# A change to a kernel

A Trainium2 kernel in raw Bass. Each change is traced through the code before it is run; then its result is given, and at the end why.

## The inputs

From the reference program:

~~~python
D_MODEL = 1024
BATCH = 1
SEQ = 512
DEPTH = 1
N_META = 16
BLOCK_Q = 128
EPS = 1e-6
NEG_INF = -1e30
SSM_WIDTH = D_MODEL // 2
SSM_GROUP = 16
SSM_GROUPS = SSM_WIDTH // SSM_GROUP
SSM_STATE = 64
DT_MIN = 1e-3
DT_MAX = 1e-1
ATT_HEADS = 4
QK_DIM = 64
V_DIM = 2 * QK_DIM
ATT_WIDTH = ATT_HEADS * V_DIM
QK_COLS = ATT_HEADS * 2 * QK_DIM
IN_COLS = SSM_WIDTH + 2 * QK_COLS + ATT_WIDTH + 2 * D_MODEL
SPLITS = (SSM_WIDTH,
          SSM_WIDTH + QK_COLS,
          SSM_WIDTH + 2 * QK_COLS,
          SSM_WIDTH + 2 * QK_COLS + ATT_WIDTH,
          SSM_WIDTH + 2 * QK_COLS + ATT_WIDTH + D_MODEL)
D_FF = ((8 * D_MODEL // 3 + 127) // 128) * 128
CONV_W = 3
DEPTH_2 = 2
GLA_HEADS = 4
GLA_DK = D_MODEL // 2 // GLA_HEADS
GLA_DV = D_MODEL // GLA_HEADS
GLA_GATE_RANK = 16
GLA_TAU = 16.0
GLA_CHUNK = 64
NSA_HEADS = 16
NSA_GROUPS = 4
NSA_HPG = NSA_HEADS // NSA_GROUPS
NSA_HEAD_DIM = D_MODEL // NSA_HEADS
CMP_BLOCK = 32
CMP_STRIDE = 16
CMP_HIDDEN = 256
SLC_BLOCK = 64
def setup_inputs(seed=0):
    out = dict(first_inputs(seed))
    for name, value in second_inputs(seed + 1).items():
        if name != "x":
            out[name + "_2"] = value
    return out
def setup_inputs(seed=0):
    import zlib
    import numpy as np
    out = dict(_drawn_inputs(seed))
    spreads = {}
    factors = {'ssm_a_re': 200.0,
     'ssm_glu_b': 8.0,
     'conv_b': 3.193,
     'gla_norm_g_2': 3.464,
     'nsa_cmp_pe_2': 3.792,
     'ssm_a_im': 10.739,
     'ssm_log_dt': 2.73,
     'ssm_b_re': 11.721,
     'ssm_b_im': 19.061,
     'ssm_c_re': 11.363,
     'ssm_c_im': 14.065}
    for name, (base, spread) in spreads.items():
        noise = np.random.default_rng([zlib.crc32(name.encode()), seed]).standard_normal(out[name].shape)
        drawn = base * np.exp(spread * noise) if base else spread * noise
        out[name] = __import__('jax').numpy.asarray(drawn.astype(out[name].dtype))
    for name, factor in factors.items():
        out[name] = (out[name] * factor).astype(out[name].dtype)
    return out
~~~

## The kernel

This version passes the check below. Parts that the changes do not touch are left out, as marked.

~~~python
# ... lines 1 to 4 stand in the diff
from concourse import mybir
F32 = mybir.dt.float32
I32 = mybir.dt.int32
U32 = mybir.dt.uint32
F32R = mybir.dt.float32r
ALU = mybir.AluOpType
ACT = mybir.ActivationFunctionType
AX = mybir.AxisListType
P = 128
D = 1024
KD = D // P
SEQ = 512
META = 16
T1 = SEQ + META
HALF = T1 // 2
TT = SEQ // P
# ... lines 21 to 24 left out
PAIRS = 16
C8 = 8
NB8 = T1 // C8
# ... lines 28 to 30 left out
GH = 4
NH = 16
# ... lines 33 to 43 left out
def constants():
# ... lines 45 to 90 left out
    def places(d, names):
        at, out = 0, {}
# ... lines 93 to 109 left out
        self.parts, self.target, self.total = [], [], [0] * RING
# ... lines 111 to 138 left out
class Split:
    def __init__(self, W, nc, ws, slabs, sizes, hi_done, lo_done, read_by):
        self.W, self.nc, self.ws, self.slabs, self.sizes = W, nc, ws, slabs, sizes
        self.hi_done, self.lo_done, self.read_by, self.slots = hi_done, lo_done, read_by, ws.shape[1]
    def part(self, q, y):
# ... lines 144 to 149 left out
    def lo(self, dve, q):
        dve.wait_ge(self.hi_done, q + 1)
        self.nc.vector.tensor_tensor(self.part(q, 1), self.W.slot(self.slabs[q])[:, 0:self.sizes[q]],
                                     self.ws[:, q % self.slots, 0, 0:self.sizes[q]], ALU.subtract).then_inc(self.lo_done, 1)
        self.W.retired_by(self.slabs[q], self.lo_done, q + 1)
    def both(self, pe, q, view):
        pe.wait_ge(self.lo_done, q + 1)
        return [view(self.part(q, y)) for y in range(2)]
THREE = ((0, 0), (0, 1), (1, 0))
def slab_view(k, w):
    return lambda s: s[:, 0:k * w].rearrange("p (k w) -> p k w", k=k)
# ... lines 161 to 164 left out
HALVES = ((0, HALF), (HALF, T1))
class Program:
    def __init__(self, nc, A, places1, places2, root):
        self.nc, self.A, self.p1, self.p2, self.root, self.stage_sems = nc, A, places1, places2, root, []
        self.ps = root.enter_context(nc.psum_tensor("ps", [P, 8, 512], F32))
# ... lines 170 to 198 left out
    def sb(self, ctx, name, shape, dt=F32):
        return ctx.enter_context(self.nc.sbuf_tensor(name, shape, dt))
# ... lines 201 to 203 left out
    def fm_slabs(self, w, c0, n, width=256):
# ... lines 205 to 207 left out
    def tm_slabs(self, w, c0=0):
# ... lines 209 to 214 left out
        units = [[None] * 3 for _ in range(NB * EG)]
# ... lines 216 to 235 left out
        A = self.A
# ... lines 237 to 293 left out
    def tm_product(self, pe, slabs, lhsT, done, before=0, bank_free=None):
# ... lines 295 to 346 left out
    def norm_stage(self, tag, tiles, src, dst, dstT, kind, gam, bet, eps, loads=(), to_dram=None, dstT_lo=None):
        nc, ps, W = self.nc, self.ps, self.W
        with self.new_stage() as ctx:
# ... lines 350 to 361 left out
            def _(act):
# ... lines 363 to 377 left out
                for i, (r, t, c0) in enumerate(tiles):
                    for hf in range(2):
                        act.wait_ge(turned, 2 * i + hf + 1)
                        to = dstT[:, 4 * hf:4 * hf + 4, c0:c0 + r]
                        nc.scalar.copy(to if dstT_lo is None else to.bitcast(F32R), banks(2 * i + hf, r)).then_inc(evac, 1)
            @block.vector
            def _(dve):
                def lo_part(i):
                    r, t, c0 = tiles[i]
# ... lines 387 to 448 left out
    def front_stage(self, m):
        nc, ps, W, A, h = self.nc, self.ps, self.W, self.A, self.h
        with self.new_stage() as ctx:
            sb = self.sb
            ident = self.ident
            hT, hlo, qkT, uT, v = m["hT"], m["hlo"], m["qkT"], m["uT"], m["v"]
            h2 = h[:].rearrange("p t d -> p (t d)")[:, 2560:5120]
            ws = sb(ctx, "fr_ws", [P, 2, 2, 2048])
            ar = sb(ctx, "fr_a", [P, 4096])
            y, junk, g1 = ar[:, 0:2048].rearrange("p (a c) -> p a c", a=2), ar[:, 2048:3072], ar[:, 3072:4096]
            E = ar[:, 0:2 * PAIRS * NB8].rearrange("p (a j n) -> p a j n", a=2, n=NB8)
            vp = ar[:, 2112:3136].rearrange("p (a j k) -> p a j k", a=2, j=4)
            tmp = ar[:, 3136:4096]
            VT = sb(ctx, "fr_V", [P, 2, 4, P])
# ... lines 463 to 465 left out
            cpad = tt[:, 512:1536].rearrange("p (a t g c) -> p a t g c", a=2, t=4, g=2)
# ... lines 467 to 476 stand in the diff
            sq = sb(ctx, "fr_sq", [P, 2, T1])
            mean64 = sb(ctx, "fr_mean64", [P, P])
            small = sb(ctx, "fr_small", [P, 128])
            gc, eps, dcol, parity, eye16 = small[:, 0:2], small[:, 2:3], small[:, 3:7], small[:, 7:9], small[:, 9:25]
            ldt, st = small[:, 25:57], small[:, 64:104].rearrange("p (a c) -> p a c", a=5)
# ... lines 482 to 492 stand in the diff
            pv = {n: prm[:, i, :] for i, n in enumerate(names)}
            x_loads = [(self.ident[:], self.const(1, "ident"))] + [(h[:, t, :], A["x"][0, t * P:(t + 1) * P, :]) for t in range(TT)]
            x_loads += [(h[0:META, TT, :], A["meta_tokens"])]
            a_loads = [(an[:, 0], A["ssm_a_re"].rearrange("o (j g) p -> (o j) (g p)", g=2)),
                       (an[:, 1], A["ssm_a_im"].rearrange("o (j g) p -> (o j) (g p)", g=2)),
                       (ldt, A["ssm_log_dt"][0].partition_broadcast(P))]
            c_loads = [(craw[:, 0], A["ssm_c_re"].rearrange("o (t j) c p -> (o j c) t p", t=4)),
                       (craw[:, 1], A["ssm_c_im"].rearrange("o (t j) c p -> (o j c) t p", t=4)),
                       (parity, self.const(1, "parity"))]
            b_loads = [(braw[:, 0], A["ssm_b_re"].rearrange("o (j g) p c -> (o g p) j c", g=2)),
                       (braw[:, 1], A["ssm_b_im"].rearrange("o (j g) p c -> (o g p) j c", g=2)),
                       (dcol, A["ssm_d"].rearrange("o (t j) c -> (o j c) t", t=4)), (eye16, self.const(1, "eye16"))]
            lam_loads = [(lam4[:, i, :], A[n][0].partition_broadcast(P)) for i, n in enumerate(("lam_q1", "lam_k1", "lam_q2", "lam_k2"))]
            m_loads = [(mean64[:], self.const(1, "mean64"))]
# ... lines 507 to 517 stand in the diff
            @block.tensor
            def _(pe):
# ... lines 520 to 525 left out
                for part in range(2):
                    for t in range(4):
                        ins = nc.tensor.transpose(ps[:, 4 + part, t * P:(t + 1) * P], cpad[:, part, t].rearrange("p g c -> p (g c)"), ident[:])
                ins.then_inc(c_turned, 1)
                for i, (r, t, c0) in enumerate(TILES1):
                    pe.wait_ge(normed, i + 1)
                    for k in range(KD):
                        n4 = 2 * i + k // 4
                        if k % 4 == 0 and n4 >= 4:
                            pe.wait_ge(low, n4 - 3)
                        ins = nc.tensor.transpose(ps[:, n4 % 4, (k % 4) * P:(k % 4) * P + r], y[0:r, i % 2, k * P:(k + 1) * P], ident[0:r, 0:r])
# ... lines 537 to 583 stand in the diff
                            pe.wait_ge(y_out, i - 1)
                        elif i:
                            pe.wait_ge(k_out, i)
                        for j in range(4):
                            o = ps[32 * j:32 * j + 32, 6, 0:P]
# ... lines 589 to 637 stand in the diff
                    act.wait_ge(x_in[1 + t], 16)
                    link(nc.scalar.activation(junk[0:r], h[0:r, t, :], ACT.Square, accum_out=st[0:r, 0, t:t + 1]))
                link(nc.scalar.activation(st[:, 1, 0:5], st[:, 0, 0:5], ACT.Ln, bias=eps, scale=1 / D))
                nc.scalar.activation(st[:, 2, 0:5], st[:, 1, 0:5], ACT.Exp, scale=-0.5).then_inc(rs, 1)
                act.wait_ge(lam_sum, 1)
                nc.scalar.activation(lt[:, 2:4], lt[:, 0:2], ACT.Exp).then_inc(lam_exp, 1)
# ... lines 644 to 648 left out
                for part in range(2):
                    for g in range(2):
                        q = slice(64 * g, 64 * g + 64)
                        nc.scalar.copy(Cc[q, part], ps[q, 4 + part, :].rearrange("p (j g c) -> p j g c", j=PAIRS, g=2)[:, :, g, :]).then_inc(c_out, 1)
                for i, (r, t, c0) in enumerate(TILES1):
                    for hf in range(2):
                        n4 = 2 * i + hf
                        act.wait_ge(turned, n4 + 1)
# ... lines 657 to 663 stand in the diff
                        src = ps[:, b:b + 2, 0:HALF]
                        act.wait_ge(proj_done, c + 1)
                    if what == "m":
                        rr = sq[:, i % 2].rearrange("p (a c) -> p a c", a=2)
                        nc.scalar.activation(rr, src, ACT.Ln, bias=eps).then_inc(proj_out, 1)
                        act.wait_ge(proj_out, c + 1)
                        nc.scalar.activation(rr, rr, ACT.Exp, scale=-0.5).then_inc(r_done, 1)
                    elif what == "p":
                        if i < 4:
                            nc.scalar.copy(uT[:, i].rearrange("p (s a n) -> p a n s", s=C8, a=2),
                                           src.rearrange("p a (n s) -> p a n s", s=C8)).then_inc(proj_out, 1)
                        else:
# ... lines 676 to 679 left out
                            nc.scalar.activation(sq[:, i % 2].rearrange("p (a c) -> p a c", a=2), src, ACT.Square).then_inc(sq_done, 1)
                            nc.scalar.activation(qkT[:, i - 4].rearrange("p (a c) -> p a c", a=2), src, ACT.Copy,
                                                 scale=gc[:, (i - 4) // 4:(i - 4) // 4 + 1]).then_inc(proj_out, 1)
                        if i % 2:
                            S.hi(act, i // 2 + 2)
                    elif what == "t":
                        n, c0 = KT[i]
                        nc.scalar.copy(v[0:n, i, :], ps[0:n, b, :]).then_inc(proj_out, 1)
                    elif what == "v":
                        act.wait_ge(vt_done, i + 1)
                        if i:
                            act.wait_ge(x_done, i)
                        for part in range(2):
                            nc.scalar.copy(VT[:, part].rearrange("p j c -> p (j c)"), ps[:, 4 + part, :]).then_inc(vt_out, 1)
                    elif what == "k":
                        act.wait_ge(k_done, i + 1)
                        if i == 0:
                            act.wait_ge(zeroed, 4)
# ... lines 698 to 703 stand in the diff
                                             ps[:, 6:8, 0:264].rearrange("p g (j n) -> p g j n", j=4), ACT.Gelu_apprx_tanh).then_inc(y_out, 1)
            @block.gpsimd
            def _(pool):
                nc.gpsimd.memset(eps, EPS).then_inc(zeroed, 1)
# ... lines 708 to 713 stand in the diff
                    pool.wait_ge(r_done, i + 1)
                    nc.gpsimd.tensor_tensor(qkT[:, i], qkT[:, i], sq[:, i % 2], ALU.mult).then_inc(q_out, 1)
                def y_home(i):
                    pool.wait_ge(y_out, i + 1)
                    for t in range(C8):
                        pool.dma_start(self.s5_y[i].rearrange("(g c) t n -> t c g n", c=16)[t],
                                       uT[16 * t:16 * t + 16, i].rearrange("p (g n) -> p g n", g=8)).then_inc(y_stored[i], 16)
                for i in range(4):
                    pool.wait_ge(proj_out, i + 1)
                    pool.dma_start(self.s5_u[i].rearrange("p s n -> p (s n)"), uT[:, i]).then_inc(u_stored, 16)
                    pool.wait_ge(u_stored, 16 * (i + 1))
                    for s in range(C8):
                        pool.dma_start(uT[16 * s:16 * s + 16, i].rearrange("p (g n) -> p g n", g=8),
                                       self.s5_u[i].rearrange("(g c) s n -> s c g n", c=16)[C8 - 1 - s]).then_inc(u_in[i], 16)
                def taps(i):
                    pool.wait_ge(k_out, i + 1)
                    pool.dma_start(self.s5_k[i], Kp[:, i % 2, :]).then_inc(k_stored, 16)
                    pool.wait_ge(k_stored, 16 * (i + 1))
                    if i >= 2:
                        pool.wait_ge(y_done, i - 1)
                    for s in range(C8):
                        pool.dma_start(T[16 * s:16 * s + 16, i % 2], self.s5_k[i].rearrange("(g c) x -> c g x", c=16)[:, :, 16 * s:16 * s + P])\
                            .then_inc(t_in[i], 16)
                normalise(0)
                taps(0)
                normalise(1)
                normalise(2)
                taps(1)
                normalise(3)
                normalise(4)
                taps(2)
                y_home(0)
                normalise(5)
                normalise(6)
                taps(3)
                y_home(1)
                normalise(7)
                y_home(2)
                y_home(3)
            @block.vector
            def _(dve):
                link = Chain(dve, own)
# ... lines 756 to 783 left out
                def low_part(i):
                    r, t, c0 = TILES1[i]
                    for hf in range(2):
# ... lines 787 to 789 left out
                        V.tensor_tensor(hlo[:, q, c0:c0 + r].bitcast(F32R), ps[:, n4 % 4, :].rearrange("p (k c) -> p k c", k=4)[:, :, 0:r],
                                        hT[:, q, c0:c0 + r], ALU.subtract).then_inc(low, 1)
# ... lines 792 to 804 left out
                dve.wait_ge(lam_in, 16 * len(lam_loads))
                for i in range(2):
# ... lines 807 to 810 left out
                    else:
                        ins.then_inc(lam_sum, 1)
                dve.wait_ge(c_in, 16 * len(c_loads))
# ... lines 814 to 821 left out
                dve.wait_ge(g_in, 16)
# ... lines 823 to 834 left out
                dve.wait_ge(lam_exp, 1)
# ... lines 836 to 854 left out
                dve.wait_ge(b_in, 16 * len(b_loads))
                dve.wait_ge(turned, 2 * len(TILES1))
                t256 = tmp[:, 0:256].rearrange("p (j c) -> p j c", c=16)
                product(bb[:, 0], bb[:, 1], over_c(pv["fre"]), over_c(pv["fim"]), braw[:, 0], braw[:, 1], t256)
                dve.wait_ge(zeroed, 4)
                for g in range(2):
                    q = slice(64 * g, 64 * g + 64)
                    link(V.tensor_copy(bpad[q, :, :, g, :], bb[q]))
# ... lines 863 to 866 left out
                for n in (1, 2, 4):
                    a, b, d = ([pw[:, r, x:x + n] for r in range(2)] for x in (1, n, n + 1))
                    b = [pw[:, r, n].unsqueeze(1).broadcast_to([P, n, PAIRS]) for r in range(2)]
                    product(d[0], d[1], a[0], a[1], b[0], b[1], tmp[:, 0:n * PAIRS].rearrange("p (n j) -> p n j", n=n))
                for i in range(4):
                    link(V.tensor_scalar(Dd[:, i, :], eye16, dcol[:, i:i + 1], None, ALU.mult))
# ... lines 873 to 879 stand in the diff
                    t_ = tmp[:, 0:512].rearrange("p (j k c) -> p j k c", j=4, c=16)
                    mul(d_[0], p_[0], b_[0])
                    mul(t_, p_[1], b_[1])
                    link(V.tensor_tensor(d_[0], d_[0], t_, ALU.subtract))
                    mul(d_[1], p_[0], b_[1])
# ... lines 885 to 891 stand in the diff
                        dve.wait_ge(c_out, 4)
                    n = C8 + 1
                    p_ = [pw[:, r, :, 4 * i:4 * i + 4].rearrange("p k j -> p j k").unsqueeze(3).broadcast_to([P, 4, n, 16]) for r in range(2)]
                    c_ = [Cc[:, r, 4 * i:4 * i + 4, :].unsqueeze(2).broadcast_to([P, 4, n, 16]) for r in range(2)]
                    d_ = [R[:, i % 2, r] for r in range(2)]
                    t_ = tmp[:, 0:64 * n].rearrange("p (j k c) -> p j k c", j=4, c=16)
                    mul(d_[0], p_[0], c_[0])
                    mul(t_, p_[1], c_[1])
                    link(V.tensor_tensor(d_[0], d_[0], t_, ALU.add))
                    mul(d_[1], p_[0], c_[1])
# ... lines 902 to 914 stand in the diff
                    link(V.tensor_tensor(zt[:, 0], zt[:, 0], zu[:, 1], ALU.add))
                    link(V.tensor_tensor(zt[:, 1], zt[:, 1], zu[:, 0], ALU.subtract))
                    for r in range(2):
                        for j in range(4):
                            n = slice(NB8 * j, NB8 * j + NB8)
                            V.tensor_tensor_scan(zu[:, r, n], pv["p2"][:, 4 * i + j:4 * i + j + 1].broadcast_to([P, NB8]), zt[:, r, n], 0.0,
                                                 ALU.mult, ALU.add).then_inc(own, 1)
                    link.n += 8
                    dve.wait_ge(own, link.n)
                    mul(zt, zu, e_[0])
                    mul(x3, zu, e_[1])
                    if i >= 2:
                        dve.wait_ge(y_done, i - 1)
# ... lines 928 to 937 stand in the diff
                a = [pv["cs"], pv["sn"]]
                for k, d in enumerate(([pv["ec"], pv["es"]], [pv["lr"], pv["li"]], [E[:, r, :, 1] for r in range(2)])):
# ... lines 940 to 944 left out
                while n < NB8 - 1:
                    w_ = min(n, NB8 - 1 - n)
                    a, d = ([E[:, r, :, x:x + w_] for r in range(2)] for x in (1, n + 1))
# ... lines 948 to 968 stand in the diff
                    sp.dma_start(uT[:, i], self.s5_y[i].rearrange("p t n -> p (t n)")).then_inc(y_in, 16)
                sp.wait_ge(y_in, 16 * 4)
    def diff_attention(self, m):
        nc, ps, W = self.nc, self.ps, self.W
        units = [(hd, i) for hd in range(H1) for i in range(TT + 1)]
        shape = [(META, META, 0)] + [(P, META + P * i, META + P * (i - 1)) for i in range(1, TT + 1)]
        KT = [(META, 0)] + [(P, META + P * t) for t in range(TT)]
        with self.new_stage() as ctx:
# ... lines 977 to 988 left out
            def _(pe):
                for it in range(N + 3):
# ... lines 991 to 1003 left out
                    if 0 <= u < N:
# ... lines 1005 to 1009 left out
                        for b in range(i + 1):
                            n, c0 = KT[b]
# ... lines 1012 to 1015 left out
                    if u >= 0:
# ... lines 1017 to 1021 left out
                        for b in range(i + 1):
                            n, c0 = KT[b]
# ... lines 1024 to 1089 left out
    def mix_stage(self, m):
        nc, ps, W, A, h = self.nc, self.ps, self.W, self.A, self.h
        with self.new_stage() as ctx:
            sb = self.sb
            hT, hlo, yT, oT = m["hT"], m["hlo"], m["uT"], m["oT"]
# ... lines 1095 to 1102 left out
            sq = h[:].rearrange("p t d -> p (t d)")[:, 0:H1 * T1].rearrange("p (a c) -> p a c", a=H1)
# ... lines 1104 to 1112 left out
            at = {x: c for c, x in enumerate(turns)}
# ... lines 1114 to 1116 left out
            KT = [(P, META + P * t, t) for t in range(TT)] + [(META, 0, TT)]
# ... lines 1118 to 1226 left out
            def _(dve):
# ... lines 1228 to 1281 left out
                for q in range(13, 17):
# ... lines 1283 to 1285 left out
                    for x in (range(5 * (q - 14), 5 * (q - 13)) if q >= 14 else ()):
                        n, c0, t = KT[x % 5]
# ... lines 1288 to 1290 left out
                for x in range(15, 20):
                    n, c0, t = KT[x % 5]
# ... lines 1293 to 1298 left out
        nc, ps, W, A, h = self.nc, self.ps, self.W, self.A, self.h
# ... lines 1300 to 1387 left out
    def ffn_down_stage(self, gT):
        nc, ps, W, h = self.nc, self.ps, self.W, self.h
        with self.new_stage() as ctx:
            ws, xs = self.split_buffers(ctx, "fd")
# ... lines 1392 to 1407 left out
    def first_block(self, stop=None):
        A, sb = self.A, self.sb
        with ExitStack() as ctx:
            with ExitStack() as mid:
                flat = self.h[:].rearrange("p t d -> p (t d)")
                m = {"hT": sb(mid, "hT", [P, KD, T1]), "hlo": sb(mid, "hT_lo", [P, KD, T1]), "uT": sb(mid, "uT", [P, 4, T1]),
                     "mlam": sb(mid, "mlam", [P, 1]), "v": flat[:, 0:2560].rearrange("p (b c) -> p b c", b=TT + 1),
                     "oT": flat[:, 2560:2560 + H1 * T1].rearrange("p (a c) -> p a c", a=H1)}
# ... lines 1416 to 1425 left out
            hT, hlo = sb(up, "ffT", [P, KD, T1]), sb(up, "ffT_lo", [P, KD, T1])
# ... lines 1427 to 1434 left out
        nc, ps, W, A = self.nc, self.ps, self.W, self.A
# ... lines 1436 to 1562 left out
        nc, ps, W = self.nc, self.ps, self.W
# ... lines 1564 to 1649 left out
        nc, ps, W, A, h = self.nc, self.ps, self.W, self.A, self.h
# ... lines 1651 to 1708 left out
        nc, ps, W, A, h = self.nc, self.ps, self.W, self.A, self.h
# ... lines 1710 to 1929 left out
                def lo(q):
                    if q >= NQ:
                        return
                    dve.wait_ge(hi_done, q + 1)
                    x = W.slot(slabs[q])
                    if down[q]:
                        ins = V.tensor_tensor(part(q, 1), x, ws[:, q % SPLITS, 0], ALU.subtract)
                    else:
                        o, x0 = (y.rearrange("p (k j w) -> p j k w", k=4, j=2) for y in (part(q, 1), ws[:, q % SPLITS, 0]))
                        ins = V.tensor_tensor(o, x.rearrange("p (j k w) -> p j k w", k=4, j=2), x0, ALU.subtract)
                    ins.then_inc(lo_done, 1)
                    W.retired_by(slabs[q], lo_done, q + 1)
# ... lines 1942 to 2037 left out
        A, sb = self.A, self.sb
# ... lines 2039 to 2074 left out
        sb = self.sb
# ... lines 2076 to 2092 left out
    def nsa_project(self, m):
        nc, ps, W, A = self.nc, self.ps, self.W, self.A
        with self.new_stage() as ctx:
# ... lines 2096 to 2103 left out
            loaded, pr_done, raw_out, sw_done, rope_done, kc_out, dup, paired, own, cosd, g_done, v_done, v_out, hi_done, lo_done = \
# ... lines 2105 to 2118 left out
            def _(pe):
                for it in range(NT + 1):
                    if it < NT:
                        kind, n, i, what = tiles[it]
# ... lines 2123 to 2225 left out
            def _(sp):
                W.send(sp)
                for kv in range(2):
                    sp.wait_ge(kc_out, 2 * kv + 2)
                    for half in range(2):
                        for gp in range(2):
                            for e in range(2):
                                to = m["kpair"][64 * e:64 * e + 64, kv, half].rearrange("p (u g) n -> p g u n", g=2)[:, gp]
# ... lines 2234 to 2242 left out
    def nsa_compress(self, m):
        nc, ps, W, A = self.nc, self.ps, self.W, self.A
        with self.new_stage() as ctx:
# ... lines 2246 to 2255 left out
            loaded, h_done, h_out, rep_done, k_done, k_out, sw_done, v_done, v_out, zeroed, own = self.sems(
# ... lines 2257 to 2339 left out
    def nsa_values_and_compressed(self, m):
        nc, ps, W, A = self.nc, self.ps, self.W, self.A
        with self.new_stage() as ctx:
# ... lines 2343 to 2382 left out
            def _(act):
                for to, frm in loads:
                    act.dma_start(to, frm).then_inc(loaded, 16)
# ... lines 2386 to 2390 left out
                for i in range(TT):
                    act.wait_ge(t_done, i + 1)
                    nc.scalar.copy(pcT[:, i].rearrange("p g q -> p (g q)"), ps[:, i, :]).then_inc(t_out, 1)
                    act.wait_ge(o_done, i + 1)
                    b = 4 + 2 * (i % 2)
                    nc.scalar.copy(m["o"][:, i, :].rearrange("p (a c) -> p a c", a=2), ps[:, b:b + 2, :]).then_inc(o_out, 1)
# ... lines 2397 to 2401 left out
            def _(dve):
# ... lines 2403 to 2406 left out
                for i in range(TT):
# ... lines 2408 to 2419 left out
                    V.tensor_tensor(x, x, st[:, i, 0].unsqueeze(2).broadcast_to([P, NH, NCMP]), ALU.subtract).then_inc(shifted, 1)
                g4 = gates[:].rearrange("p t (h c) -> p t h c", c=3)
                link(V.tensor_tensor(g4[:, :, :, 0], g4[:, :, :, 0], anyb[:].unsqueeze(2).broadcast_to([P, TT, NH]), ALU.mult))
                for i in range(TT):
# ... lines 2424 to 2428 left out
                    V.tensor_tensor(x, x, st[:, i, 2].unsqueeze(2).broadcast_to([P, NH, NCMP]), ALU.mult).then_inc(p_done, 1)
# ... lines 2430 to 2432 left out
    def nsa_attention(self, m):
        nc, ps, W = self.nc, self.ps, self.W
        with self.new_stage() as ctx:
# ... lines 2436 to 2439 left out
            st = sb(ctx, "na_st", [P, 4, 8])
# ... lines 2441 to 2447 stand in the diff
            def _(pe):
                for it in range(N + 2):
                    if it < N:
# ... lines 2451 to 2454 left out
                        for j in range(2):
                            half = (hd + j) % 2
                            r = slice(64 * half, 64 * half + 64)
# ... lines 2458 to 2534 left out
    def nsa_out(self, m):
        nc, ps, W, h = self.nc, self.ps, self.W, self.h
        with self.new_stage() as ctx:
            turned, t_out, split_done, split_used, y_done, y_out, own = self.sems(
                "no", "turned", "t_out", "split_done", "split_used", "y_done", "y_out", "own")
            ws, xs = self.split_buffers(ctx, "no")
# ... lines 2541 to 2568 left out
def build(nc, A, out, places1, places2, stop=None):
# ... lines 2570 to 2588 left out
    arrays, A = {}, {}
# ... lines 2590 to 2594 left out
        A[name] = nc.dram_tensor(f"in_{name}", a.shape, _mybir.dt.from_np(a.dtype), kind="ExternalInput").ap()
# ... lines 2596 to 2599 left out
~~~

## The check

Each version is built for the chip and then run in the instruction-level simulator with its race detector on. The run must end, and the outputs must be finite and agree with the reference within bounds. A version can fail by a data race, a semaphore race, a deadlock, NaN or inf, wrong values, a read of memory that it has not written, or a refusal by the build. The simulator fills memory that was never written with NaN and refuses most reads of bytes that still belong to an earlier tile. The race detector takes semaphore waits and drains, with what follows from them, as order. Queue order serves between TensorE's matmuls and transposes, except in the row-tile case below; on another engine it does not order a compute instruction's write after an earlier compute instruction's read, whatever the distance. It also counts as data races, when nothing orders them, two engines on one PSUM bank and 32-partition quadrant, reads included; two matmuls from different row tiles of one tiling mode into one bank and quadrant; and two Pool instructions in which different Q7 cores both read or both write the same 16 partitions, the cores being counted from each operand's start partition. A wait on an engine's compute instruction covers its earlier compute instructions. Most reads of SBUF or PSUM bytes last written under another tensor's name are refused, padding included.

## Change 1, to the kernel above

~~~diff
--- before.py
+++ after.py
@@ -1,4 +1,5 @@
 from contextlib import ExitStack, contextmanager
+import itertools
 import math
 import numpy as np
 import concourse.bass as bass
@@ -467,10 +468,12 @@
             R = sb(ctx, "fr_R", [P, 2, 2, 4, C8 + 1, 16])
             lam4 = R[:, 1].rearrange("p a j k c -> p (a j k c)")[:, 0:256].rearrange("p (a c) -> p a c", a=4)
             lt = sb(ctx, "fr_lt", [P, 4])
+            xs = sb(ctx, "fr_xs", [P, 528])
+            braw = xs[:, 0:512].rearrange("p (a j c) -> p a j c", a=2, c=16)
             prm = sb(ctx, "fr_prm", [P, 28, PAIRS])
             ki = sb(ctx, "fr_ki", [P, PAIRS], I32)
             pw = sb(ctx, "fr_pw", [P, 2, C8 + 1, PAIRS])
-            braw, bb, Cc = (sb(ctx, n, [P, 2, PAIRS, 16]) for n in ("fr_braw", "fr_bb", "fr_C"))
+            bb, Cc = (sb(ctx, n, [P, 2, PAIRS, 16]) for n in ("fr_bb", "fr_C"))
             bpad = sb(ctx, "fr_bpad", [P, 2, PAIRS, 2, 16])
             Kp = sb(ctx, "fr_K", [P, 2, 240])
             Dd = sb(ctx, "fr_D", [P, 4, 16])
@@ -482,11 +485,11 @@
             an = sq[0:16, 0, 0:256].rearrange("p (a c) -> p a c", a=2)
             x_in, u_in, t_in, y_stored = (self.sems("fr_" + n, *range(c)) for n, c in (("x_in", 6), ("u_in", 4), ("t_in", 4), ("y_stored", 4)))
             (a_in, c_in, b_in, g_in, m_in, lam_in, zeroed, start, a_turned, sin_in, sin_out, padded, c_turned, c_out, rs, normed, turned, evac, low,
-             lam_sum, lam_exp, hi_done, lo_done, proj_done, proj_out, v_read, vt_built, vt_done, vt_out, r_built, k_done, k_out, kd_out, x_done, x_read,
+             lam_sum, lam_exp, hi_done, lo_done, proj_done, proj_out, v_read, vt_built, vt_done, vt_out, r_built, k_done, k_out, x_done, x_out, x_read,
              s_out, y_done, y_out, sq_done, r_done, q_out, u_stored, k_stored, y_in, own, actown) = self.sems(
                 "fr", "a_in", "c_in", "b_in", "g_in", "m_in", "lam_in", "zeroed", "start", "a_turned", "sin_in", "sin_out", "padded", "c_turned",
                 "c_out", "rs", "normed", "turned", "evac", "low", "lam_sum", "lam_exp", "hi_done", "lo_done", "proj_done", "proj_out", "v_read", "vt_built",
-                "vt_done", "vt_out", "r_built", "k_done", "k_out", "kd_out", "x_done", "x_read", "s_out", "y_done", "y_out", "sq_done",
+                "vt_done", "vt_out", "r_built", "k_done", "k_out", "x_done", "x_out", "x_read", "s_out", "y_done", "y_out", "sq_done",
                 "r_done", "q_out", "u_stored", "k_stored", "y_in", "own", "act_own")
             names = ("are", "aim", "ldt", "dt", "th", "mag", "lr", "li", "sn", "sh", "nre", "den", "rden",
                      "fre", "fim", "x", "kf", "r", "q", "p2", "t0", "t1", "at", "cs", "ec", "es")
@@ -507,11 +510,17 @@
             for i, n in enumerate(("q_norm_g", "k_norm_g")):
                 for g in range(2):
                     m_loads.append((gc[64 * g:64 * g + 64, i:i + 1], A[n].rearrange("o d -> d o")))
-            order = [("p", 0), ("p", 1), ("p", 2), ("p", 3), ("p", 4), ("v", 0), ("p", 5), ("m", 0), ("k", 0), ("x", 0), ("p", 6), ("m", 1),
-                     ("v", 1), ("p", 7), ("m", 2), ("k", 1), ("x", 1), ("p", 8), ("m", 3), ("y", 0), ("v", 2), ("p", 9), ("m", 4), ("k", 2),
-                     ("x", 2), ("p", 10), ("m", 5), ("y", 1), ("v", 3), ("p", 11), ("m", 6), ("k", 3), ("x", 3), ("t", 0), ("m", 7), ("y", 2),
-                     ("t", 1), ("t", 2), ("y", 3), ("t", 3), ("t", 4)]
-            turn = {x: i for i, x in enumerate([x for x in order if x[0] in "pmt"])}
+            order = [("p", 0), ("p", 1), ("p", 2), ("p", 3), ("p", 4, ("v", 0)), ("p", 5, ("x", 0)), ("m", 0), ("p", 6, ("k", 0), ("v", 1)),
+                     ("m", 1), ("p", 7, ("x", 1)), ("m", 2), ("p", 8, ("k", 1)), ("m", 3), ("p", 9), ("m", 4), ("p", 10, ("y", 0)), ("m", 5),
+                     ("p", 11, ("v", 2), ("x", 2)), ("m", 6), ("t", 0, ("k", 2)), ("m", 7), ("t", 1, ("y", 1)), ("t", 2, ("v", 3), ("x", 3)),
+                     ("t", 3, ("k", 3)), ("t", 4, ("y", 2))]
+            steps = {"v": 8, "x": 16, "k": 12, "y": 24}
+            turn = {x[0:2]: i for i, x in enumerate(order)}
+            moves = []
+            for x in order:
+                moves += [q for q in x[2:] if q[0] != "x"] + [x[0:2]]
+                moves += {("p", 5): [("x", 0)], ("p", 9): [("x", 1)], ("t", 0): [("x", 2)], ("t", 2): [("x", 3)]}.get(x[0:2], [])
+            moves += [("y", 3)]
             KT = [(META, 0)] + [(P, META + P * t) for t in range(TT)]
             S = Split(W, nc, ws, self.n_in[0:8], [2048] * 8, hi_done, lo_done, [(proj_done, turn["p", 2 * i + 1] + 1) for i in range(6)])
             block = ctx.enter_context(nc.Block())
@@ -537,47 +546,32 @@
                         if k % 4 == 3:
                             ins.then_inc(turned, 1)
                 pe.wait_ge(low, 2 * len(TILES1))
-                for what, i in order:
-                    if what in "pmt":
-                        c = turn[what, i]
-                        b = 2 * (c % 2)
-                        if c >= 2:
-                            pe.wait_ge(proj_out, c - 1)
-                    if what == "p":
-                        w = S.both(pe, i // 2, slab_view(KD, 256))
-                        for hf, (a, e) in enumerate(HALVES):
-                            for k in range(KD):
-                                for wa, xa in THREE:
-                                    ins = nc.tensor.matmul(ps[:, b + hf, 0:HALF], w[wa][:, k, (i % 2) * P:(i % 2) * P + P],
-                                                           (hT, hlo)[xa][:, k, a:e].bitcast(F32R), start=(k == 0 and wa == xa),
-                                                           stop=(k == KD - 1 and wa == 1))
-                        ins.then_inc(proj_done, 1)
-                    elif what == "m":
-                        if i == 0:
-                            pe.wait_ge(m_in, 16 * len(m_loads))
-                        pe.wait_ge(sq_done, i + 1)
-                        for hf, (a, e) in enumerate(HALVES):
-                            ins = nc.tensor.matmul(ps[:, b + hf, 0:HALF], mean64[:], sq[:, i % 2, a:e], start=True, stop=True)
-                        ins.then_inc(proj_done, 1)
-                    elif what == "t":
-                        n, c0 = KT[i]
-                        for j in range(2):
-                            w = S.both(pe, 6 + j, slab_view(KD, 256))
-                            for k in range(KD):
-                                for xa, wa in THREE:
-                                    ins = nc.tensor.matmul(ps[0:n, b, 256 * j:256 * j + 256], (hT, hlo)[xa][:, k, c0:c0 + n].bitcast(F32R),
-                                                           w[wa][:, k, :], start=(k == 0 and wa == xa), stop=(k == KD - 1 and xa == 1))
-                        ins.then_inc(proj_done, 1)
-                    elif what == "v":
+                def piece(what, i):
+                    U = uT[:, i].rearrange("p (g n) -> p g n", g=8)
+                    if what == "v":
                         pe.wait_ge(vt_built, i + 1)
                         if i == 0:
                             pe.wait_ge(c_out, 4)
                         else:
-                            pe.wait_ge(x_read, i)
+                            pe.wait_ge(x_out, i)
                         for part in range(2):
                             for j in range(4):
                                 ins = nc.tensor.transpose(ps[:, 4 + part, P * j:P * j + P], vp[:, part, j, :], ident[:])
-                        ins.then_inc(vt_done, 1)
+                                if part and j == 3:
+                                    ins.then_inc(vt_done, 1)
+                                yield
+                    elif what == "x":
+                        pe.wait_ge(vt_out, 2 * i + 2)
+                        pe.wait_ge(u_in[i], 16 * C8)
+                        for part in range(2):
+                            for j in range(4):
+                                for g in range(2):
+                                    q = slice(64 * g, 64 * g + 64)
+                                    ins = nc.tensor.matmul(ps[q, 4 + part, NB8 * j:NB8 * j + NB8], VT[:, part, j, q], U[:, 2 * j + g, :],
+                                                           start=True, stop=True)
+                                    if part and j == 3 and g:
+                                        ins.then_inc(x_done, 1)
+                                    yield
                     elif what == "k":
                         pe.wait_ge(r_built, i + 1)
                         if i >= 2:
@@ -589,49 +583,80 @@
                             for part in range(2):
                                 nc.tensor.matmul(o, bpad[:, part, 4 * i + j].rearrange("p g c -> p (g c)"),
                                                  R[:, i % 2, part, j, 0:C8, :].rearrange("p k c -> p (k c)"), start=(part == 0), stop=False)
+                                yield
                             ins = nc.tensor.matmul(o[:, 0:16], ident[:, 32 * j:32 * j + 32], Dd[:, i, :], start=False, stop=True)
-                        ins.then_inc(k_done, 1)
-                    elif what == "x":
-                        pe.wait_ge(vt_out, 2 * i + 2)
-                        pe.wait_ge(u_in[i], 16 * C8)
-                        U = uT[:, i].rearrange("p (g n) -> p g n", g=8)
-                        for part in range(2):
-                            for j in range(4):
-                                for g in range(2):
-                                    q = slice(64 * g, 64 * g + 64)
-                                    ins = nc.tensor.matmul(ps[q, 4 + part, NB8 * j:NB8 * j + NB8], VT[:, part, j, q], U[:, 2 * j + g, :],
-                                                           start=True, stop=True)
-                        ins.then_inc(x_done, 1)
+                            if j == 3:
+                                ins.then_inc(k_done, 1)
+                            yield
                     else:
                         pe.wait_ge(t_in[i], 16 * C8)
                         pe.wait_ge(s_out, i + 1)
                         pe.wait_ge(k_out, min(i + 2, 4))
                         if i:
                             pe.wait_ge(y_out, i)
-                        U = uT[:, i].rearrange("p (g n) -> p g n", g=8)
                         for g8 in range(8):
                             j, g = divmod(g8, 2)
                             q = slice(64 * g, 64 * g + 64)
                             o = ps[:, 6 + g, NB8 * j:NB8 * j + NB8]
                             nc.tensor.matmul(o, T[:, i % 2, g8, :], U[:, g8, :], start=True, stop=False)
+                            yield
                             for part in range(2):
+                                at = 1056 + 528 * (i % 2) + 264 * part + NB8 * j
                                 ins = nc.tensor.matmul(o[:, 1:NB8], R[q, i % 2, part, j, 1:C8 + 1, :].rearrange("p k c -> p (k c)"),
-                                                       h2[q, 1056 + 528 * (i % 2) + 264 * part + NB8 * j:1056 + 528 * (i % 2) + 264 * part + NB8 * j + NB8 - 1],
-                                                       start=False, stop=(part == 1))
-                        ins.then_inc(y_done, 1)
+                                                       h2[q, at:at + NB8 - 1], start=False, stop=(part == 1))
+                                if part and g8 == 7:
+                                    ins.then_inc(y_done, 1)
+                                yield
+                for what, i, *woven in order:
+                    c = turn[what, i]
+                    b = 2 * (c % 2)
+                    if c >= 2:
+                        pe.wait_ge(proj_out, c - 1)
+                    pieces = itertools.chain(*(piece(*x) for x in woven))
+                    total, n_pass, n_step = sum(steps[x[0]] for x in woven), 0, 0
+                    if what == "p":
+                        w = S.both(pe, i // 2, slab_view(KD, 256))
+                        for hf, (a, e) in enumerate(HALVES):
+                            for k in range(KD):
+                                for wa, xa in THREE:
+                                    ins = nc.tensor.matmul(ps[:, b + hf, 0:HALF], w[wa][:, k, (i % 2) * P:(i % 2) * P + P],
+                                                           (hT, hlo)[xa][:, k, a:e].bitcast(F32R), start=(k == 0 and wa == xa),
+                                                           stop=(k == KD - 1 and wa == 1))
+                                    n_pass += 1
+                                    if n_pass == 48:
+                                        ins.then_inc(proj_done, 1)
+                                    while n_step * 48 < total * n_pass:
+                                        next(pieces)
+                                        n_step += 1
+                    elif what == "m":
+                        if i == 0:
+                            pe.wait_ge(m_in, 16 * len(m_loads))
+                        pe.wait_ge(sq_done, i + 1)
+                        for hf, (a, e) in enumerate(HALVES):
+                            ins = nc.tensor.matmul(ps[:, b + hf, 0:HALF], mean64[:], sq[:, i % 2, a:e], start=True, stop=True)
+                        ins.then_inc(proj_done, 1)
+                    else:
+                        n, c0 = KT[i]
+                        for j in range(2):
+                            w = S.both(pe, 6 + j, slab_view(KD, 256))
+                            for k in range(KD):
+                                for xa, wa in THREE:
+                                    ins = nc.tensor.matmul(ps[0:n, b, 256 * j:256 * j + 256], (hT, hlo)[xa][:, k, c0:c0 + n].bitcast(F32R),
+                                                           w[wa][:, k, :], start=(k == 0 and wa == xa), stop=(k == KD - 1 and xa == 1))
+                                    n_pass += 1
+                                    if n_pass == 48:
+                                        ins.then_inc(proj_done, 1)
+                                    while n_step * 48 < total * n_pass:
+                                        next(pieces)
+                                        n_step += 1
+                    for _ in pieces:
+                        pass
+                for _ in piece("y", 3):
+                    pass
             @block.scalar
             def _(act):
-                act.dma_start(g1, A["norm1_g"][0].partition_broadcast(P)).then_inc(g_in, 16)
                 for to, frm in a_loads:
                     act.dma_start(to, frm).then_inc(a_in, 16)
-                for to, frm in c_loads:
-                    act.dma_start(to, frm).then_inc(c_in, 16)
-                for to, frm in lam_loads:
-                    act.dma_start(to, frm).then_inc(lam_in, 16)
-                for to, frm in b_loads:
-                    act.dma_start(to, frm).then_inc(b_in, 16)
-                for to, frm in m_loads:
-                    act.dma_start(to, frm).then_inc(m_in, 16)
                 act.wait_ge(zeroed, 4)
                 link = Chain(act, actown)
                 for i, (r, t, c0) in enumerate(TILES1):
@@ -657,7 +682,7 @@
                         nc.scalar.copy(hT[:, 4 * hf:4 * hf + 4, c0:c0 + r].bitcast(F32R),
                                        ps[:, n4 % 4, :].rearrange("p (k c) -> p k c", k=4)[:, :, 0:r]).then_inc(evac, 1)
                 S.hi(act, 1)
-                for what, i in order:
+                for what, i in moves:
                     if what in "pmt":
                         c = turn[what, i]
                         b = 2 * (c % 2)
@@ -698,6 +723,11 @@
                         if i >= 2:
                             act.wait_ge(k_stored, 16 * (i - 1))
                         nc.scalar.copy(Kp[:, i % 2, 112:240], ps[:, 6, 0:P]).then_inc(k_out, 1)
+                    elif what == "x":
+                        act.wait_ge(x_done, i + 1)
+                        if i:
+                            act.wait_ge(x_read, i)
+                        nc.scalar.copy(xs[:].rearrange("p (a c) -> p a c", a=2), ps[:, 4:6, 0:264]).then_inc(x_out, 1)
                     elif what == "y":
                         act.wait_ge(y_done, i + 1)
                         nc.scalar.activation(uT[:, i].rearrange("p (j g n) -> p g j n", g=2, j=4),
@@ -708,6 +738,12 @@
                 nc.gpsimd.memset(st[:, 0, :], 0.0).then_inc(zeroed, 1)
                 nc.gpsimd.memset(Kp[:], 0.0).then_inc(zeroed, 1)
                 nc.gpsimd.memset(bpad[:], 0.0).then_inc(zeroed, 1)
+                for to, frm in lam_loads:
+                    pool.dma_start(to, frm).then_inc(lam_in, 16)
+                for to, frm in b_loads:
+                    pool.dma_start(to, frm).then_inc(b_in, 16)
+                for to, frm in m_loads:
+                    pool.dma_start(to, frm).then_inc(m_in, 16)
                 pool.wait_ge(m_in, 16 * len(m_loads))
                 nc.gpsimd.tensor_scalar(gc[:, 0:1], gc[:, 0:1], 0.125, None, ALU.mult).then_inc(start, 1)
                 def normalise(i):
@@ -873,7 +909,7 @@
                 def build_v(i):
                     if i:
                         dve.wait_ge(vt_done, i)
-                        dve.wait_ge(r_built, i)
+                        dve.wait_ge(r_built, min(i, 2))
                     p_ = [pw[:, r, 0:C8, 4 * i:4 * i + 4].rearrange("p k j -> p j k").unsqueeze(3).broadcast_to([P, 4, C8, 16]) for r in range(2)]
                     b_ = [bb[:, r, 4 * i:4 * i + 4, :].unsqueeze(2).broadcast_to([P, 4, C8, 16]) for r in range(2)]
                     d_ = [vp[:, r].rearrange("p j (k c) -> p j k c", c=16) for r in range(2)]
@@ -885,7 +921,7 @@
                     mul(t_, p_[1], b_[0])
                     V.tensor_tensor(d_[1], d_[1], t_, ALU.add).then_inc(vt_built, 1)
                 def build_r(i):
-                    dve.wait_ge(vt_built, min(i + 1, 4))
+                    dve.wait_ge(vt_built, (1, 2, 3, 4)[i])
                     if i >= 2:
                         dve.wait_ge(y_done, i - 1)
                     if i == 0:
@@ -902,13 +938,13 @@
                     mul(t_, p_[1], c_[0])
                     V.tensor_tensor(d_[1], d_[1], t_, ALU.subtract).then_inc(r_built, 1)
                 def scan(i):
-                    dve.wait_ge(x_done, i + 1)
-                    dve.wait_ge(r_built, min(i + 1, 4))
+                    dve.wait_ge(x_out, i + 1)
+                    dve.wait_ge(r_built, (2, 2, 3, 4)[i])
                     zt, zu = (h2[:, 528 * x:528 * x + 528].rearrange("p (a c) -> p a c", a=2) for x in range(2))
                     s_ = h2[:, 1056 + 528 * (i % 2):1584 + 528 * (i % 2)].rearrange("p (a c) -> p a c", a=2)
                     x3 = tmp[:, 0:528].rearrange("p (a c) -> p a c", a=2)
                     e_ = [E[:, r, 4 * i:4 * i + 4, :].rearrange("p j n -> p (j n)").unsqueeze(1).broadcast_to([P, 2, 264]) for r in range(2)]
-                    X = ps[:, 4:6, 0:264]
+                    X = xs[:].rearrange("p (a c) -> p a c", a=2)
                     mul(zt, X, e_[0])
                     V.tensor_tensor(zu, X, e_[1], ALU.mult).then_inc(x_read, 1)
                     dve.wait_ge(x_read, i + 1)
@@ -928,10 +964,13 @@
                     link(V.tensor_tensor(s_[:, 0], zt[:, 0], x3[:, 1], ALU.subtract))
                     V.tensor_tensor(s_[:, 1], zt[:, 1], x3[:, 0], ALU.add).then_inc(s_out, 1)
                     dve.wait_ge(s_out, i + 1)
+                S.lo(dve, 2)
                 build_v(0)
                 build_r(0)
-                S.lo(dve, 2)
-                dve.wait_ge(r_built, 1)
+                S.lo(dve, 3)
+                build_v(1)
+                build_r(1)
+                dve.wait_ge(r_built, 2)
                 mul(pv["p2"], pv["mag"], pv["mag"])
                 mul(pv["p2"], pv["p2"], pv["p2"])
                 mul(pv["p2"], pv["p2"], pv["p2"])
@@ -948,21 +987,28 @@
                     b = [E[:, r, :, n:n + 1].broadcast_to([P, PAIRS, w_]) for r in range(2)]
                     product(d[0], d[1], a[0], a[1], b[0], b[1], tmp[:, 0:PAIRS * w_].rearrange("p (j n) -> p j n", j=PAIRS))
                     n += w_
-                S.lo(dve, 3)
-                for i in range(4):
-                    if i < 3:
-                        build_v(i + 1)
-                        dve.wait_ge(vt_built, i + 2)
-                    else:
-                        S.lo(dve, 7)
-                    scan(i)
-                    if i < 3:
-                        build_r(i + 1)
-                        S.lo(dve, i + 4)
+                    if n == 32:
+                        S.lo(dve, 4)
+                scan(0)
+                build_v(2)
+                S.lo(dve, 5)
+                dve.wait_ge(vt_built, 3)
+                scan(1)
+                build_r(2)
+                S.lo(dve, 6)
+                build_v(3)
+                dve.wait_ge(vt_built, 4)
+                scan(2)
+                build_r(3)
+                S.lo(dve, 7)
+                scan(3)
             @block.sync
             def _(sp):
                 for n, (to, frm) in enumerate(x_loads):
                     sp.dma_start(to, frm).then_inc(x_in[n], 16)
+                for to, frm in c_loads:
+                    sp.dma_start(to, frm).then_inc(c_in, 16)
+                sp.dma_start(g1, A["norm1_g"][0].partition_broadcast(P)).then_inc(g_in, 16)
                 W.send(sp)
                 for i in range(4):
                     sp.wait_ge(y_stored[i], 16 * C8)
@@ -2441,7 +2487,7 @@
             causal = sb(ctx, "na_causal", [P, P])
             loaded, s_done, maxed, exped, t_done, t_out, o_done, o_out, own = self.sems(
                 "na", "loaded", "s_done", "maxed", "exped", "t_done", "t_out", "o_done", "o_out", "own")
-            units = [(hd, i) for i in range(TT) for hd in range(NH)]
+            units = [(hd, i) for hd in range(NH) for i in (0, 3, 1, 2)]
             N = len(units)
             block = ctx.enter_context(nc.Block())
             @block.tensor
~~~

### Trace

1. Hunks in order.
- `itertools` is imported.
- SBUF: new `xs` [P, 528]. `braw` becomes a view of `xs[:, 0:512]` and its own tensor goes.
- Semaphores: `kd_out` goes, `x_out` comes.
- `order` becomes projection turns with woven pieces; `turn` and `moves` are derived from it.
- TensorE: v, x, k and y become the generator `piece` (banks 4, 5 and 6, 7), stepped between projection passes (banks 0 to 3).
- ScalarE: c, lam, b, m and g loads leave its queue; it walks `moves`; a new "x" branch copies banks 4, 5 to `xs`.
- Pool: lam, b and m loads are added. Its normalise/taps/y_home list is not in the diff.
- VectorE: waits in `build_v`, `build_r` and `scan` change, X is read from `xs`, and the `S.lo` calls move.
- Sync: c and g loads are added.
- `nsa_attention`: `units` is reordered.

2. Space and names. `xs` is 2112 bytes against 2048 for the old `braw`, so growth is 64 bytes. Both views carry one tensor name. The b DMA writes 512 columns, read after `b_in`. The ScalarE copy writes all 528 (2 x 264) before `scan` reads them behind `x_out`. Could that copy overtake the read of `braw`? x 0 needs `vt_out`, which needs `vt_built` 1, issued after the `bb` product. `link`/`own` order is not fully printed, but `build_v(0)` consumes `bb`. Closed.

3. Do the generators yield as often as `steps` says? v: 2x4 = 8. x: 2x4x2 = 16. k: 4x(2+1) = 12. y: 8x(1+2) = 24. All agree. Passes per turn are 2x8x3 = 48 for p and for t. The `while n_step * 48 < total * n_pass` loop stops at n_step = total, so `next` never runs out. `ins` inside `piece` is its own local, so `proj_done` stays on the projection matmul.

4. PSUM. Does weaving break a group? Pieces use banks 4 to 7 and projections 0 to 3; `first_mm` clears only its own bank, as the Trainium skill's PSUM page says. Within 6 and 7, y(i) waits `k_out, min(i + 2, 4)`, k(2) and k(3) keep the `y_out` wait of the old branch, and y row tiles 0 and 64 go to banks 6 and 7 separately. For 4 and 5, v(i) waits `x_out, i`, and x(i) waits `vt_out, 2 * i + 2`. Closed.

5. VectorE hazards. `build_r(1)` now comes early and writes R[:, 1], where `lam4` lay. The lam read raised `lam_sum`, ScalarE then raised `lam_exp`, and VectorE waited `lam_exp, 1`: ordered. `tmp`: `build_v(1)` waits `r_built` 1, `build_r(1)` waits `vt_built` 2, and the p2 work waits `r_built` 2. `build_v(2)` waits `r_built` 2. Closed.

6. ScalarE's `moves`, expanded: p0 p1 p2 p3 v0 p4 p5 x0 m0 k0 v1 p6 m1 p7 m2 k1 p8 m3 p9 x1 m4 y0 p10 m5 v2 p11 m6 k2 t0 x2 m7 y1 t1 v3 t2 x3 k3 t3 y2 t4 y3.

7. Early trips. VectorE `S.lo(dve, 2)` needs `hi_done` 3, given after p1. `S.lo(dve, 3)` needs 4, given after p3. p4 weaves v0 (`vt_built` 1). p5 weaves x0 (`vt_out` 2 from move v0, `u_in[0]` from Pool's first loop). `S.lo(dve, 4)` needs `hi_done` 5, given after p5. It is emitted when n reaches 32; the start of n is left out, but doubling from `E[..., 1]` passes 32. `scan(0)` has `x_out` 1. All proceed.

8. Middle trips. v1 needs `x_out` 1 and `vt_built` 2. x1 in p7 needs `vt_out` 4, from move v1 before p6. k1 in p8 needs `k_out` 1. p8 and p9 need `lo_done` 5, and `scan(1)` gets `x_out` 2 after p9. y0 in p10 needs `t_in[0]`, `s_out` 1 and `k_out` 2. v2 and x2 in p11 need `vt_built` 3, `x_out` 2 and `vt_out` 6 from move v2. TensorE reaches the end of p11.

9. Pool against the new place of k2. Pool runs: n0, taps(0), n1, n2, taps(1), n3, n4, taps(2), y_home(0), n5, n6, taps(3) and so on. taps(i) begins with `pool.wait_ge(k_out, i + 1)`. So normalise(5) comes after `k_out` 3, which is move k2.

10. Who needs normalise(5)? p9 squares into `sq[:, 1]`; m5 reads it and ScalarE's Exp writes rr there; normalise(5) reads `sq[:, 5 % 2]` and raises `q_out` to 6. p11 then runs `nc.scalar.activation(sq[:, i % 2]...)` with 11 % 2 = 1, the same bytes. That write must come after normalise(5), so it needs `q_out` 6. The wait itself is in lines 676 to 679, left out. It must exist there or in an equivalent form, since otherwise the passing kernel would race with Pool's read.

11. Does it hold for the earlier turns?
- p6 needs `q_out` 1 (n0 after m0): met.
- p7 needs 2: n1 follows taps(0), and k0 is before p6: met.
- p8 needs 3: n2 needs m2: met.
- p9 needs 4: n3 follows taps(1), and k1 is before p8: met.
- p10 needs 5: n4 needs m4: met.
- p11 needs 6: n5 follows taps(2), which needs `k_out` 3. Move k2 stands two places after p11. Not met.

In the old order ("k", 2) stood before ("p", 10), so the same wait was satisfied.

12. Can anything else free it? Only ScalarE raises `k_out`, in program order. TensorE's k2 is woven in t0, turn 19, which first waits `proj_out` 18, and the eighteenth is p11's own copy (turn 17). So ScalarE at p11 waits for Pool, Pool at taps(2) waits for ScalarE's k2, and TensorE waits for p11 as well. The cycle is closed on every schedule.

13. Other places. `m_loads` on Pool's queue precede its `m_in` wait, and the `zeroed` memsets precede them. `sp` carries c and g before the weights. `units` in `nsa_attention` is a later stage whose body is mostly left out; it is not reached.

14. Weighing. Banks, weave counts and buffer reuse close. The remaining fault is the three-way wait at p11 in the first block, certain if the `sq` wait exists. Were it absent, the fault would be a race on `sq`. The forecast is a deadlock.

Verdict before the run: it deadlocks (chance of passing: 4 in 100).

### Result

The version deadlocked.

~~~text
DeadlockException: Deadlock detected!
simulate(): machine quiescent with 7 timeline(s) still parked — deadlock:
  Core 0: PL waits for ACT, ACT waits for PL.
  Core 0: PL is stuck at I-1581 (DMACopy, kernel.py:766): fr_k_out (Sem156) is 2 and must be >= 3. ACT I-1449 (TensorCopy, kernel.py:725) would add 1, but comes 9 instructions after I-1438, where ACT is stuck; 1 more instruction would add to it.
  Core 0: ACT is stuck at I-1438 (Activation, kernel.py:705): fr_q_out (Sem165) is 5 and must be >= 6. PL I-1602 (TensorTensor, kernel.py:751) would add 1, but comes 18 instructions after I-1581, where PL is stuck; 2 more instructions would add to it.
  Core 0: SP is stuck at I-2280 (DMACopy, kernel.py:136): fr_lo_done (Sem147) is 7 and must be >= 8. DVE I-2219 (TensorTensor, kernel.py:153) would add 1, but comes 25 instructions after I-2178, where DVE is stuck.
  Core 0: PE is stuck at I-883 (EventSemaphore, just before kernel.py:644): fr_proj_out (Sem149) is 17 and must be >= 18. ACT I-1439 (Activation, kernel.py:706) would add 1, but comes 1 instruction after I-1438, where ACT is stuck; 7 more instructions would add to it.
  Core 0: DVE is stuck at I-2178 (EventSemaphore, just before kernel.py:812): fr_x_out (Sem158) is 2 and must be >= 3. ACT I-1454 (TensorCopy, kernel.py:730) would add 1, but comes 12 instructions after I-1438, where ACT is stuck; 1 more instruction would add to it.
~~~

## Trying a fix

Steps 11 and 12 found it: Pool's taps(2) holds `fr_k_out` at 2 of 3, and ScalarE's p11 holds `fr_q_out` at 5 of 6. Step 7's check missed a sibling: t0 needs `S.lo(dve, 7)`, queued behind scan(2) (move x2 follows t0) and build_r(3) (y1 follows t0).

~~~diff
--- before.py
+++ after.py
@@ -778,7 +778,7 @@
                 normalise(3)
                 normalise(4)
+                normalise(5)
                 taps(2)
                 y_home(0)
-                normalise(5)
                 normalise(6)
                 taps(3)
@@ -999,7 +999,7 @@
                 build_v(3)
                 dve.wait_ge(vt_built, 4)
+                S.lo(dve, 7)
                 scan(2)
                 build_r(3)
-                S.lo(dve, 7)
                 scan(3)
             @block.sync
~~~

normalise(5) needs only m5, which precedes p11, so `q_out` reaches 6. The early `S.lo(dve, 7)` needs `hi_done` 8, given after p11, whose v2 and x2 need nothing later from VectorE. t0 then completes, x2 frees scan(2), and y1 frees build_r(3). taps(2) still precedes y2, its first user. No space or count changes. The risk left is unprinted code, above all the reordered `units` in `nsa_attention`. Chance of passing: 77 in 100.

The patched version passed the check.

The passing run confirms both moves together, though not on a chip. The patch cures the deadlock: Pool's sixth `q_out` increment now comes before its wait in `taps(2)`, VectorE's eighth `lo_done` increment comes before its wait in `scan(2)`, and no wait is dropped. The `S.lo(dve, 7)` hunk was not tested alone. Corrections: `taps(2)` waits on `fr_k_out` and so holds up `fr_q_out`, with p11 the reverse, and "Step 7's check" ended at `S.lo(dve, 4)`. `y_home(0)` still queues behind `taps(2)`, as in the change.

## Why change 1 failed

An engine blocked on a semaphore cannot issue the later instruction that would release its partner. That follows from the code and the message. In the starting kernel k2 preceded p10, so `taps(2)` could finish before p11 needed `normalise(5)`. The same rule governs t0: a turn that reads slab 7 cannot precede work that `S.lo(dve, 7)` stands behind. The waits are the program's own, so a chip would hang too.

The trace in hindsight. The forecast of a deadlock was right, by the reported cause; steps 9 to 12 decided it. Step 10 inferred the `q_out` wait from left-out lines, and the message settles that it exists on ScalarE.

Step 14 is false in "The remaining fault is the three-way wait": by the code t0's second slab closes another cycle, which no step traced. Its "Were it absent, the fault would be a race on `sq`" is therefore incomplete, because that cycle would remain. The reported cycle names two engines, Pool and ScalarE, and TensorE waits on ScalarE. The first run stopped before t0's cycle could show; the patched version removes both.

To carry over. When work is reordered on some engines of a semaphore-linked pipeline, walk every engine's list, changed or not, against the new order, through the last trips, and check that each awaited increment comes before the point where its own engine blocks on the waiter, directly or through other engines.
